# Hybrid trunk layer with pooling, state-space scan, gated projections and final norm

A Trainium2 kernel in Tile, and a series of changes to it. Each change is traced through the code, then its result is given.

The kernel runs a list of matmul steps: weight chunks are loaded by the sync queue, split into float32r high and low parts, and multiplied on the tensor engine into PSUM banks that `post` callbacks drain. Each step's `pre` callbacks bring in other work, such as loading, transposing and squaring the input `x` or computing `rstd`. The state-space branch `ssm()` is a generator placed in `bg` and advanced one yield at a time between steps, while its intermediates pass through DRAM tiles such as `L_d`, `K_d` and `g_d`. Short-lived tiles share 11 slots of `st_p`, activations 32 slots of `s_p`, and large tiles two slots of `q_p`. Dependencies follow the order in which the code issues accesses, and `store` delays an output DMA by a counted number of `emit` calls.

## The inputs

The reference program's inputs, by name, type and shape:

~~~text
x: float32 [1, 1024, 2048]
p: float32 [1, 1, 1024, 256]
norm_gain: float32 [1, 2048]
w_in: float32 [1, 2048, 4096]
w_pool: float32 [1, 4, 256, 256]
pool_scale: float32 [1, 1024]
a_re: float32 [1, 64, 64]
a_im: float32 [1, 64, 64]
log_dt: float32 [1, 64]
b_re: float32 [1, 64, 64, 16]
b_im: float32 [1, 64, 64, 16]
c_re: float32 [1, 64, 16, 64]
c_im: float32 [1, 64, 16, 64]
d_skip: float32 [1, 1024]
w_glu: float32 [1, 1024, 2048]
w_out: float32 [1, 2048, 2048]
w_ple: float32 [1, 256, 2048]
w_ple_gate: float32 [1, 2048, 2048]
final_gain: float32 [2048]
~~~

## The kernel

This version passes the check below. Parts that the changes do not touch are left out, as marked.

~~~python
from contextlib import ExitStack
import concourse.bass as bass
import concourse.tile as tile
from concourse import mybir
from concourse._compat import with_exitstack
from concourse.masks import make_identity
F32 = mybir.dt.float32
F32R = mybir.dt.float32r
I32 = mybir.dt.int32
AF = mybir.ActivationFunctionType
ALU = mybir.AluOpType
PSUM = bass.MemoryType.PSUM
DRAM = bass.MemoryType.DRAM
P = 128
L = 1024
HT = 512
D = 2048
KD = D // P
W = 1024
KW = W // P
G = 64
N = 64
C = 16
T = 8
NC = L // T
EPS = 1e-6
A_RE_MAX = -1e-4
MAGIC = 12582912.0
NAW = 4
LW = 1
S0 = 40
X0, X1, X2 = 4, 6, 12
NW = 6
@with_exitstack
def hybrid_trunk(ctx: ExitStack, tc: tile.TileContext, x, p, norm_gain, w_in, w_pool, pool_scale,
                 a_re, a_im, log_dt, b_re, b_im, c_re, c_im, d_skip, w_glu, w_out, w_ple,
                 w_ple_gate, final_gain, out):
    nc = tc.nc
    sp = nc.sync
    dve = nc.vector
    act = nc.scalar
    pool = nc.gpsimd
    pe = nc.tensor
    x = x[0]
    p = p[0, 0]
# ... lines 46 to 52 left out
    cst = ctx.enter_context(tc.tile_pool(name="cst", bufs=1))
    s_p = ctx.enter_context(tc.tile_pool(name="s_p", bufs=32))
    q_p = ctx.enter_context(tc.tile_pool(name="q_p", bufs=2))
    r_p = ctx.enter_context(tc.tile_pool(name="r_p", bufs=3))
    w_p = ctx.enter_context(tc.tile_pool(name="w_p", bufs=NW))
    st_p = ctx.enter_context(tc.tile_pool(name="st_p", bufs=11))
    mm_p = ctx.enter_context(tc.tile_pool(name="mm_p", bufs=4, space=PSUM))
    aux_p = ctx.enter_context(tc.tile_pool(name="aux_p", bufs=4, space=PSUM))
    dr = ctx.enter_context(tc.tile_pool(name="dr", bufs=1, space=DRAM))
    ctx.enter_context(tc.manual_schedule())
    xT_d = dr.tile([D, L], F32, name="xT_d")
    u_d = dr.tile([W, T, NC], F32, name="u_d")
    g_d = dr.tile([W, T, NC], F32, name="g_d")
    sg_d = dr.tile([W, L], F32, name="sg_d")
    pg_d = dr.tile([W, L], F32, name="pg_d")
    ya_d = dr.tile([W, L], F32, name="ya_d")
    h_d = dr.tile([D, L], F32, name="h_d")
    B_d = dr.tile([P, G, P], F32, name="B_d")
    L_d = dr.tile([P, G, P], F32, name="L_d")
    K_d = dr.tile([G * C * P + P], F32, name="K_d")
    def st(dt=F32, shape=(P, HT), name="st"):
        return st_p.tile(list(shape), dt, tag="st", name=name)
    def slot(name):
        return s_p.tile([P, 2, HT], F32R, tag="S", name=name)
    def aux(name="aux"):
        return aux_p.tile([P, HT], F32, tag="aux", name=name)
    def f(ap):
        return ap.bitcast(F32)
    def tt(eng, o, a, b, op):
        eng.tensor_tensor(out=o, in0=a, in1=b, op=op)
    def ts(eng, o, a, s1, op0, s2=None, op1=None):
        if op1 is None:
            eng.tensor_scalar(out=o, in0=a, scalar1=s1, scalar2=None, op0=op0)
        else:
            eng.tensor_scalar(out=o, in0=a, scalar1=s1, scalar2=s2, op0=op0, op1=op1)
    def stt(o, a, s, b, op0, op1):
        dve.scalar_tensor_tensor(out=o, in0=a, scalar=s, in1=b, op0=op0, op1=op1)
    ident = cst.tile([P, P], F32, name="ident")
    make_identity(nc, ident)
    ones = cst.tile([P, P], F32, name="ones")
    dve.memset(ones, 1.0)
    inv = cst.tile([P, 16], F32, name="inv")
    for i in range(16):
        pool.memset(inv[:, i:i + 1], 1.0 / (i + 1))
    sgn = cst.tile([P, 2], F32, name="sgn")
# ... lines 98 to 101 left out
    mhalf = cst.tile([P, 4], F32, name="mhalf")
    pool.memset(mhalf, -0.5)
    AR = cst.tile([P, 64], F32, name="AR")
    AI = cst.tile([P, 64], F32, name="AI")
    AR2 = cst.tile([P, 64], F32, name="AR2")
    AI2 = cst.tile([P, 64], F32, name="AI2")
    tA = cst.tile([P, 64], F32, name="tA")
    tB = cst.tile([P, 64], F32, name="tB")
    dT = cst.tile([16, G], F32, name="dT")
    parT = cst.tile([P, 40], F32, name="parT")
    mask = cst.tile([P, T], F32, name="mask")
# ... lines 113 to 116 left out
    rstd = cst.tile([P, L], F32, tag="rs", name="rstd")
    ssq = cst.tile([P, 2, 4, 9], F32, name="ssq")
    rs4 = cst.tile([P, 2, 4], F32, name="rs4")
    chunks = []
    steps = []
    def chunk(ap, nk):
        chunks.append({"ap": ap, "nk": nk, "raw": None, "last": None})
        return len(chunks) - 1
    def step(ch, kk, mats, pre=(), post=()):
        chunks[ch]["last"] = len(steps)
        steps.append({"ch": ch, "kk": kk, "mats": mats, "pre": list(pre), "post": list(post),
                      "w": None, "nw": 1, "dur": 1.28 * len(mats)})
    def wide_step(ch, mats, post=()):
        if ch is not None:
            chunks[ch]["last"] = len(steps)
        steps.append({"ch": ch, "kk": None, "mats": mats, "pre": [], "post": list(post),
                      "w": None, "nw": 0 if ch is None else 2, "dur": 0.64 * len(mats)})
# ... lines 134 to 137 left out
    late = []
    def store(o, i, n=1):
        late.append([n, o, i])
    def emit_stores(every=False):
        for e in list(late):
            e[0] -= 1
            if e[0] < 0 or every:
                late.remove(e)
                sp.dma_start(out=e[1], in_=e[2])
    def load(c):
        ch = chunks[c]
        ch["raw"] = r_p.tile([P, 4, P], F32, tag="raw", name="raw")
        o = ch["raw"][:, 0:ch["nk"]]
        if len(ch["ap"].shape) == 2:
            o = o.rearrange("p a c -> p (a c)")
        sp.dma_start(out=o, in_=ch["ap"])
    def split(s):
# ... lines 155 to 162 left out
        w = w_p.tile([P, 2, 2, P], F32R, tag="w", name="w")
# ... lines 164 to 166 left out
    def split_wide(raw):
        hi, lo = (w_p.tile([P, 2, 2, P], F32R, tag="w", name="w").rearrange(
            "p a b c -> p (a b c)") for _ in range(2))
        act.copy(out=hi, in_=raw)
        tt(dve, lo, raw, f(hi), ALU.subtract)
        return hi, lo
    def run_mats(s):
# ... lines 174 to 185 left out
        for key, ks, start, stop in sd["mats"]:
            if start:
                banks[key] = mm_p.tile([P, HT], F32, tag="mm", name="mm")
# ... lines 189 to 194 left out
    SA = 4
    state = {"split": 0, "load": 0}
    def emit_loads():
        while state["load"] < len(chunks):
            c = state["load"]
            if c >= 3 and chunks[c - 3]["last"] >= state["split"]:
                return
            load(c)
            state["load"] += 1
    def emit(s):
        emit_loads()
        emit_stores()
        while (state["split"] <= min(s + SA, len(steps) - 1)
               and sum(d["nw"] for d in steps[s:state["split"] + 1]) <= NW):
            ch = steps[state["split"]]["ch"]
            if ch is not None and ch >= state["load"]:
                emit_loads()
                if ch >= state["load"]:
# ... lines 213 to 218 left out
        while clock[1] <= clock[0]:
            for g in list(bg):
                if next(g, "end") == "end":
                    bg.remove(g)
            clock[1] += 2.56
        run_mats(s)
# ... lines 225 to 228 left out
    def block(wap, ks, halves, akey, bkey, post):
        n = len(ks)
        for c0 in range(0, n, 4):
            nk = min(4, n - c0)
            ch = chunk(wap[:, c0:c0 + nk], nk)
            for kk in range(0, nk, 2):
                k = c0 + kk
                mats = [((bkey, h), [(akey(ks[k + i]), h) for i in range(2)], k == 0, k + 2 == n)
                        for h in halves]
                last = k + 2 == n
                step(ch, kk, mats, post=[(lambda h=h: post(h)) for h in halves] if last else ())
    xq = {}
    def x_load(h, j):
        def ld(o, c, n):
            sp.dma_start(out=o, in_=x[h * HT:(h + 1) * HT, c:c + n].rearrange(
                "(t q) c -> q t c", q=P))
        if h and j == 7:
            xq[h, j] = [st(name="xl").rearrange("p (t c) -> p t c", t=4) for _ in range(2)]
            for d in range(2):
                ld(xq[h, j][d], j * 256 + d * P, P)
            return
        if h:
            t = s_p.tile([P, 4, 256], F32, tag="S", name="xs")
        else:
            if j % 4 == 0:
                xq["t"] = q_p.tile([P, 4, 4, 256], F32, tag="Q", name="xq")
            t = xq["t"][:, j % 4]
        xq[h, j] = [t[:, :, 0:P], t[:, :, P:]]
        xq["w", h, j] = t
        ld(t, j * 256, 256)
    def x_proc(h, j):
        for d, xr in enumerate(xq[h, j]):
            k = 2 * j + d
            b = aux()
            for i in range(4):
                pe.transpose(b[:, i * P:(i + 1) * P], xr[:, i], ident)
            xt = st(name="xt")
            act.copy(out=xt, in_=b)
            sl = slot("hn")
            acts[("hn", k), h] = sl
            ts(dve, sl[:, 0], xt, parT[:, k:k + 1], ALU.mult)
            stt(sl[:, 1], xt, parT[:, k:k + 1], f(sl[:, 0]), ALU.mult, ALU.subtract)
            store(xT_d[k * P:(k + 1) * P, h * HT:(h + 1) * HT], xt, 2)
    def x_sq(h, j):
        junk = st(name="junk")
        xr = xq.pop((h, j))
        if h and j == 7:
            for i in range(4):
                for d in range(2):
                    act.activation(out=junk[:, 0:P], in_=xr[d][:, i], func=AF.Square,
                                   accum_out=ssq[:, h, i, j + d:j + d + 1])
            return
        w = xq.pop(("w", h, j))
        for i in range(4):
            act.activation(out=junk[:, 0:256], in_=w[:, i], func=AF.Square,
                           accum_out=ssq[:, h, i, j:j + 1])
    def x_rstd_a(h):
        dve.tensor_reduce(out=rs4[:, h], in_=ssq[:, h, :, 0:8 + h], axis=mybir.AxisListType.X, op=ALU.add)
        ts(dve, rs4[:, h], rs4[:, h], 1.0 / D, ALU.mult, EPS, ALU.add)
        tt(pool, rs4[:, h], rs4[:, h], mhalf, ALU.pow)
    def x_rstd_d(h):
        dg = st(name="dg")
        for i in range(4):
            ts(dve, dg[:, i * P:(i + 1) * P], ident, rs4[:, h, i:i + 1], ALU.mult)
        xq["dg", h] = dg
    def x_rstd_b(h):
        b = aux()
        dg = xq.pop(("dg", h))
        for i in range(4):
            pe.matmul(out=b[:, i * P:(i + 1) * P], lhsT=ones, rhs=dg[:, i * P:(i + 1) * P],
                      start=True, stop=True)
        act.copy(out=rstd[:, h * HT:(h + 1) * HT], in_=b)
    def rs(h):
        return rstd[:, h * HT:(h + 1) * HT]
    def u_post(mb):
        def post(h):
            o = st(name="u")
            b = banks.pop((("u", mb), h))
            tt(dve, o.rearrange("p (t k) -> p k t", t=T), b.rearrange("p (k t) -> p k t", t=T),
               rs(h).rearrange("p (k t) -> p k t", t=T), ALU.mult)
            store(u_d[mb * P:(mb + 1) * P, :, h * 64:(h + 1) * 64],
                  o.rearrange("p (t k) -> p t k", t=T))
        return post
    def gate_post(nm, mb, dst):
        def post(h):
            b = banks.pop(((nm, mb), h))
            tt(dve, b, b, rs(h), ALU.mult)
            s = st(name="gs")
            act.activation(out=s, in_=b, func=AF.Sigmoid)
            tt(dve, s, s, b, ALU.mult)
            store(dst[mb * P:(mb + 1) * P, h * HT:(h + 1) * HT], s, 2)
        return post
    def hn_key(k):
        return ("hn", k)
    ALLK = list(range(KD))
    def in_cols(col):
        return w_in[:, :, col * P:(col + 1) * P]
    def u_raw(mb):
        o = xq["u", mb] = st(name="u")
        dve.tensor_copy(out=o.rearrange("p (t k) -> p k t", t=T),
                        in_=banks.pop((("u", mb), 0)).rearrange("p (k t) -> p k t", t=T))
    def u_scale(mb):
        o = xq.pop(("u", mb))
        ov = o.rearrange("p (t k) -> p t k", t=T)
        tt(dve, ov, ov, rs(0).rearrange("p (k t) -> p t k", t=T), ALU.mult)
        store(u_d[mb * P:(mb + 1) * P, :, 0:64], ov)
    NH = 4
    first = {}
    for h in range(2):
        for c0 in range(0, KD, 4):
            cols = [in_cols(16 + mb)[:, c0:c0 + 4] for mb in range(NH)]
            if c0 in (4, 8):
                chs = {(kk, mb): (c, kk) for mb in range(NH)
                       for c in [chunk(cols[mb], 4)] for kk in (0, 2)}
            else:
                chs = {(kk, mb): (chunk(cols[mb][:, kk:kk + 2], 2), 0) for kk in (0, 2)
                       for mb in range(NH)}
            for kk, mb in chs:
                k = c0 + kk
                first.setdefault((h, k // 2), len(steps))
                last = k + 2 == KD
                step(*chs[kk, mb], [((("u", mb), h), [(("hn", k), h), (("hn", k + 1), h)],
                                     k == 0, last)],
                     post=[lambda mb=mb, h=h: u_post(mb)(h) if h else u_raw(mb)] if last else ())
    for (h, j), at in first.items():
        at = max(1, at - X1)
        if h or j:
            steps[at]["pre"].append(lambda h=h, j=j: x_proc(h, j))
        steps[at + 1]["pre"].append(lambda h=h, j=j: x_sq(h, j))
        if h or j >= X0:
            steps[max(1, at - X2)]["pre"].append(lambda h=h, j=j: x_load(h, j))
    for h in range(2):
        at = first[h, 7] - 4
        steps[at]["pre"].append(lambda h=h: x_rstd_a(h))
        steps[at + 2]["pre"].append(lambda h=h: x_rstd_d(h))
        steps[at + 4]["pre"].append(lambda h=h: x_rstd_b(h))
    for mb in range(NH):
        steps[max(first[1, 0], first[0, 7] - X1 + 8) + mb]["pre"].append(lambda mb=mb: u_scale(mb))
    for mb in range(NH, KW):
        block(in_cols(16 + mb), ALLK, (0, 1), hn_key, ("u", mb), u_post(mb))
    pr = {}
    def wait(n):
        for _ in range(n):
            yield
    def both(*gens):
        gens = list(gens)
        while gens:
            gens = [g for g in gens if next(g, "end") != "end"]
            yield
    def ss_prep():
        qa = q_p.tile([P, 4096], F32, tag="Q", name="qa")
        qb = q_p.tile([P, 4096], F32, tag="Q", name="qb")
        PR = qa[:, 0:576].rearrange("p (i g) -> p i g", i=9)
        PI = qa[:, 576:1152].rearrange("p (i g) -> p i g", i=9)
        tmp = qa[:, 1152:2176].rearrange("p (i g) -> p i g", i=16)
        big = qa[:, 2176:3200]
        M1, M2, L1, L2 = (qb[:, i * 1024:(i + 1) * 1024] for i in range(4))
        pr.update(PR=PR, PI=PI, M1=M1.rearrange("p (g c) -> p g c", c=C),
                  M2=M2.rearrange("p (g c) -> p g c", c=C),
                  L1=L1.rearrange("p (g c) -> p g c", c=C),
                  L2=L2.rearrange("p (g c) -> p g c", c=C), qa=qa, qb=qb)
        na = st(name="na")
        nav = na[0:64, 0:256].rearrange("g (r j n) -> g r j n", r=2, j=2)
        for j in range(2):
            sp.dma_start(out=nav[:, 0, j], in_=a_re[0])
            sp.dma_start(out=nav[:, 1, j], in_=a_im[0])
        sp.dma_start(out=na[0:64, 256:272], in_=d_skip[0].rearrange("(g c) -> g c", c=C))
        sp.dma_start(out=tmp[:, 0], in_=log_dt[0].partition_broadcast(P))
        nb = qb[0:64, 0:2048].rearrange("g (q c) -> g q c", c=C)
        for r, src in enumerate((b_re, b_im)):
            sp.dma_start(out=qb[0:64, r * 1024:(r + 1) * 1024],
                         in_=src[0].rearrange("g n c -> g (n c)"))
        yield from wait(NAW)
        b = aux()
        for r in range(2):
            pe.transpose(b[:, r * 64:(r + 1) * 64], na[0:64, r * 128:(r + 1) * 128],
                         ident[0:64, 0:64])
        pe.transpose(b[0:16, 128:192], na[0:64, 256:272], ident[0:64, 0:64])
        LR, LI, DT, MG, AN, K_, R_, E_, S_, CO, QR, QI, X1, X2 = (tmp[:, i] for i in range(1, 15))
        dve.tensor_copy(out=dT, in_=b[0:16, 128:192])
        ts(dve, LR, b[:, 0:64], A_RE_MAX, ALU.min)
        dve.tensor_copy(out=LI, in_=b[:, 64:128])
        def exp(o, a):
            ts(pool, R_, a, -87.0, ALU.max, 88.0, ALU.min)
            ts(pool, K_, R_, 1.4426950408889634, ALU.mult, MAGIC, ALU.add)
            ts(pool, K_, K_, MAGIC, ALU.subtract)
            for v in (-0.693359375, 2.12194440e-4):
                ts(pool, E_, K_, v, ALU.mult)
                tt(pool, R_, R_, E_, ALU.add)
            c = [1.0, 1.0, 1 / 2, 1 / 6, 1 / 24, 1 / 120, 1 / 720, 1 / 5040]
            ts(pool, E_, R_, c[7], ALU.mult)
            for i in range(6, 0, -1):
                ts(pool, E_, E_, c[i], ALU.add)
                tt(pool, E_, E_, R_, ALU.mult)
            ts(pool, K_, K_, 127.0, ALU.add, 8388608.0, ALU.mult)
            pool.tensor_copy(out=S_.bitcast(I32), in_=K_)
            ts(pool, E_, E_, 1.0, ALU.add)
            tt(pool, o, E_, S_, ALU.mult)
        tt(pool, X1, LR, LR, ALU.mult)
        tt(pool, X2, LI, LI, ALU.mult)
        tt(pool, X1, X1, X2, ALU.add)
        exp(DT, tmp[:, 0])
        yield from wait(4)
        for j in range(2):
            b = aux()
            for c in range(8):
                pe.transpose(b[:, c * 64:(c + 1) * 64], nb[:, :, 8 * j + c], ident[0:64, 0:64])
            bv = b.rearrange("p (c g) -> p g c", c=8)
            sl = slice(8 * j, 8 * j + 8)
            act.copy(out=pr["L1"][:, :, sl], in_=bv)
            dve.tensor_copy(out=pr["L2"][0:64, :, sl], in_=bv[64:128])
            dve.tensor_copy(out=pr["L2"][64:128, :, sl], in_=bv[0:64])
            yield
        dve.reciprocal(out=X1, in_=X1)
        tt(pool, X2, LR, DT, ALU.mult)
        exp(MG, X2)
        yield from wait(4)
        tt(pool, AN, LI, DT, ALU.mult)
        ts(pool, K_, AN, 0.15915494309189535, ALU.mult, MAGIC, ALU.add)
        ts(pool, K_, K_, MAGIC, ALU.subtract)
        for v in (-6.28125, -0.0019350051879882812, -3.019915981956753e-07):
            ts(pool, E_, K_, v, ALU.mult)
            tt(pool, AN, AN, E_, ALU.add)
        ts(pool, AN, AN, 3.1415925, ALU.min, -3.1415925, ALU.max)
        yield from wait(2)
        act.activation(out=S_, in_=AN, func=AF.Sin)
        act.activation(out=CO, in_=AN, func=AF.Sin, scale=0.5)
        tt(pool, CO, CO, CO, ALU.mult)
        ts(pool, CO, CO, -2.0, ALU.mult, 1.0, ALU.add)
        tt(pool, PR[:, 7], MG, CO, ALU.mult)
        tt(pool, PI[:, 7], MG, S_, ALU.mult)
        pool.memset(PR[:, 8], 1.0)
        pool.memset(PI[:, 8], 0.0)
        ts(pool, E_, PR[:, 7], -1.0, ALU.add)
        tt(pool, QR, E_, LR, ALU.mult)
        tt(pool, X2, PI[:, 7], LI, ALU.mult)
        tt(pool, QR, QR, X2, ALU.add)
        tt(pool, QR, QR, X1, ALU.mult)
        tt(pool, QI, PI[:, 7], LR, ALU.mult)
        tt(pool, X2, E_, LI, ALU.mult)
        tt(pool, QI, QI, X2, ALU.subtract)
        tt(pool, QI, QI, X1, ALU.mult)
        for lo, n in ((7, 1), (6, 2), (4, 4)):
            src = slice(8 - n, 8)
            dst = slice(8 - 2 * n, 8 - n)
            ar = PR[:, 8 - n:9 - n].to_broadcast([P, n, 64])
            ai = PI[:, 8 - n:9 - n].to_broadcast([P, n, 64])
            o1 = big[:, 0:n * 64].rearrange("p (i g) -> p i g", i=n)
            tt(pool, PR[:, dst], PR[:, src], ar, ALU.mult)
            tt(pool, o1, PI[:, src], ai, ALU.mult)
            tt(pool, PR[:, dst], PR[:, dst], o1, ALU.subtract)
# ... lines 480 to 495 left out
        def bc(v):
            return v.unsqueeze(2).to_broadcast([P, G, C])
# ... lines 498 to 504 left out
        tt(pool, pr["M2"], pr["M2"], bt, ALU.add)
        yield from wait(14)
    def bc4(v, g0):
        return v[:, g0:g0 + 4].unsqueeze(2).to_broadcast([P, 4, T, C])
    def pw(v, g0, i0):
        return v[:, i0:i0 + T, g0:g0 + 4].rearrange("p i g -> p g i").unsqueeze(3).to_broadcast(
            [P, 4, T, C])
# ... lines 512 to 534 left out
    def ss_l():
# ... lines 536 to 541 left out
        for q in range(5):
            cur = None
            if q < 4:
                cn = st(name="cn")
                for j in range(2):
                    rows = slice((2 * q + j) * P, (2 * q + j + 1) * P)
                    for i, s in enumerate((cr, ci, cr)):
                        sp.dma_start(out=cn[:, j * 192 + i * 64:j * 192 + (i + 1) * 64],
                                     in_=s[rows])
                cur = q, cn
            if prev:
                qp, cn = prev
                b = aux()
                for j in range(2):
                    for i in range(2):
                        pe.transpose(b[:, (i * 2 + j) * P:(i * 2 + j + 1) * P],
                                     cn[:, j * 192 + i * 64:j * 192 + i * 64 + P], ident)
                gs = slice(16 * qp, 16 * qp + 16)
                ts(dve, pr["L1"][:, gs], b[:, 0:256].rearrange("p (g c) -> p g c", c=C),
                   sgn[:, 1:2], ALU.mult)
                ts(dve, pr["L2"][:, gs], b[:, 256:512].rearrange("p (g c) -> p g c", c=C),
                   -1.0, ALU.mult)
            prev = cur
# ... lines 565 to 567 left out
        for g0 in range(0, G + 4, 4):
            cur = None
            if g0 < G:
                m = st(name="lm")
                w = st(name="lw")
                mv = m.rearrange("p (g i c) -> p g i c", g=4, i=T)
                wv = w.rearrange("p (g i c) -> p g i c", g=4, i=T)
                tt(dve, mv, bc4(pr["L1"], g0), pw(pr["PR"], g0, 1), ALU.mult)
                tt(pool, wv, bc4(pr["L2"], g0), pw(pr["PI"], g0, 1), ALU.mult)
                tt(pool, m, m, w, ALU.add)
                cur = g0, m, w
            if prev:
                gp, m, w = prev
                b = aux()
                for i in range(4):
                    pe.matmul(out=b[0:16, i * P:(i + 1) * P], lhsT=pr["M1"][:, gp + i],
                              rhs=m[:, i * P:(i + 1) * P], start=True, stop=True)
                lo = st(name="lo")
                act.copy(out=lo.rearrange("p (g c i) -> p g i c", g=4, i=T),
                         in_=m.rearrange("p (g i c) -> p g i c", g=4, i=T))
                store(L_d[:, gp:gp + 4], lo.rearrange("p (g m) -> p g m", g=4))
                del m, lo
                yield
                o = st(name="ko")
                ov = o[0:16].rearrange("p (g m) -> p g m", g=4)
                wk = w[0:16, 0:64].rearrange("p (g c) -> p g c", g=4)
                act.copy(out=o[0:16], in_=b[0:16])
                tt(dve, wk, ident[0:16, 0:16].unsqueeze(1).to_broadcast([16, 4, 16]),
                   dT[:, gp:gp + 4].unsqueeze(2).to_broadcast([16, 4, 16]), ALU.mult)
                tt(dve, ov[:, :, 112:128], ov[:, :, 112:128], wk, ALU.add)
                store(K_d[0:G * C * P].rearrange("(g c m) -> c g m", c=C, m=P)[:, gp:gp + 4], ov)
            prev = cur
            yield from wait(LW)
    V = {}
    def u_rows(dst, g0):
        sp.dma_start(out=dst.rearrange("p (g k) -> p g k", g=4),
                     in_=u_d.rearrange("(g c) t k -> (c t) g k", c=C)[:, g0:g0 + 4])
    def ss_v():
        for i in range(2):
            V[i] = q_p.tile([P, 64, 64], F32, tag="Q", name="V")
        tiles = {}
        def ld(g0):
            if g0 < G:
                bt = st(name="vb")
                ut = st(name="vu")
                sp.dma_start(out=bt.rearrange("p (g m) -> p g m", g=4), in_=B_d[:, g0:g0 + 4])
                u_rows(ut, g0)
                tiles[g0] = bt, ut
        ld(0)
        yield
        ld(4)
        yield
        for g0 in range(0, G, 4):
            ld(g0 + 8)
            bt, ut = tiles.pop(g0)
            b = aux()
            for i in range(4):
                pe.matmul(out=b[:, i * P:(i + 1) * P], lhsT=bt[:, i * P:(i + 1) * P],
                          rhs=ut[:, i * P:(i + 1) * P], start=True, stop=True)
            n = 0
            bv = b.rearrange("p (c e k) -> p c e k", c=2, e=2)
            for e in range(2):
                for r in range(2):
                    for hf in range(2):
                        o = V[hf][e * 64:e * 64 + 64, :, r * 32 + g0 // 2:r * 32 + g0 // 2 + 2]
                        i = bv[r * 64:r * 64 + 64, :, e, hf * 64:hf * 64 + 64]
                        if n % 2:
                            dve.tensor_copy(out=o.rearrange("p k c -> p c k"), in_=i)
                        else:
                            act.copy(out=o.rearrange("p k c -> p c k"), in_=i)
                        n += 1
            yield
    def cmul(eng, cur, prev, ar, ai, t1, t2):
# ... lines 641 to 645 left out
        tt(eng, t2.rearrange(a, r=2), sw, ai.rearrange(a, r=2), ALU.mult)
        tt(eng, cur, cur, t1, ALU.add)
        tt(eng, cur, cur, t2, ALU.add)
    def bulk(eng, cur, prev):
        n = cur.shape[1]
        t1 = st(name="t1")[:, 0:n * 64].rearrange("p (k c) -> p k c", c=64)
        t2 = st(name="t2")[:, 0:n * 64].rearrange("p (k c) -> p k c", c=64)
        cmul(eng, cur, prev, AR.unsqueeze(1).to_broadcast([P, n, 64]),
             AI.unsqueeze(1).to_broadcast([P, n, 64]), t1, t2)
    def ss_scan():
        for j in range(8):
            v = V[j // 4][:, (j % 4) * 16:(j % 4) * 16 + 16]
            bulk(pool if j % 2 else dve, v[:, 1::2], v[:, 0::2])
            yield
        yield
        for k in range(3, NC, 2):
            prev = V[(k - 2) // 64][:, (k - 2) % 64]
            cur = V[k // 64][:, k % 64]
            cmul(dve, cur, prev, AR2, AI2, tA, tB)
            if k % 16 == 15:
                a = k - 15
                v = V[a // 64]
                a %= 64
                if a:
                    bulk(pool, v[:, a:a + 16:2], v[:, a - 1:a + 14:2])
                else:
                    bulk(pool, v[:, 2:16:2], v[:, 1:14:2])
                    if k > 64:
                        bulk(pool, v[:, 0:1], V[0][:, 63:64])
            if k % 4 == 3:
                yield
        yield
    def ss_y():
        tiles = {}
        def ld(g0):
            if g0 >= G:
                return
            ttl, ut, lt = (st(name=nm) for nm in ("yt", "yu", "yl"))
            kr = K_d[g0 * C * P:]
            sp.dma_start(out=ttl.rearrange("p (g m) -> p g m", g=4),
                         in_=bass.AP(tensor=kr.tensor, offset=kr.offset,
                                     ap=[[C, P], [C * P, 4], [1, P]]))
            u_rows(ut, g0)
            sp.dma_start(out=lt.rearrange("p (g m) -> p g m", g=4), in_=L_d[:, g0:g0 + 4])
            tiles[g0] = [lt, ttl, ut]
        def mask_t(g0):
            if g0 >= G:
                return
            tm = st(name="ytm")
            tt(pool, tm.rearrange("p (g c i) -> p g i c", g=4, i=T),
               tiles[g0][1].rearrange("p (g i c) -> p g i c", g=4, i=T),
               mask.unsqueeze(1).unsqueeze(3).to_broadcast([P, 4, T, C]), ALU.mult)
            tiles[g0][1] = tm
        def shift(g0):
            if g0 >= G:
                return
            sv = st(name="ys")
            tiles[g0].append(sv)
            sv = sv.rearrange("p (c e k) -> p e c k", c=2, e=2)
            c = g0 // 2
            n = 0
            for e in range(2):
                dve.memset(sv[:, e, :, 0:1], 0.0)
                for r in range(2):
                    for hf in range(2):
                        w = 64 - hf
                        o = sv[r * 64:r * 64 + 64, e, :, hf * 64 + 1:hf * 64 + 1 + w]
                        i = V[hf][e * 64:e * 64 + 64, 0:w, r * 32 + c:r * 32 + c + 2]
                        i = i.rearrange("p k c -> p c k")
                        if n % 2:
                            dve.tensor_copy(out=o, in_=i)
                        else:
                            act.copy(out=o, in_=i)
                        n += 1
        ld(0)
        yield
        ld(4)
        shift(0)
        yield
        mask_t(0)
        yield
        c0 = 1.5957691216057308
        for g0 in range(0, G, 4):
            lt, ttl, ut, sv = tiles.pop(g0)
            b = aux()
            for i in range(4):
                o = b[:, i * P:(i + 1) * P]
                pe.matmul(out=o, lhsT=ttl[:, i * P:(i + 1) * P], rhs=ut[:, i * P:(i + 1) * P],
                          start=True, stop=False)
                pe.matmul(out=o, lhsT=lt[:, i * P:(i + 1) * P], rhs=sv[:, i * P:(i + 1) * P],
                          start=False, stop=True)
            del lt, ttl, ut, sv
            shift(g0 + 4)
            q = st(name="yq")
            act.activation(out=q, in_=b, func=AF.Square)
            ts(dve, q, q, c0 * 0.044715, ALU.mult, c0, ALU.add)
            tt(dve, q, q, b, ALU.mult)
            act.activation(out=q, in_=q, func=AF.Sigmoid)
            tt(dve, q, q, b, ALU.mult)
            store(g_d.rearrange("(g c) t k -> (c t) g k", c=C)[:, g0:g0 + 4],
                  q.rearrange("p (g k) -> p g k", g=4))
            del q
            yield
            mask_t(g0 + 4)
            ld(g0 + 8)
            yield
    def ssm():
        yield from ss_prep()
        yield from both(ss_b(), ss_l())
        yield
        yield from ss_v()
        yield from ss_scan()
        yield from ss_y()
    steps[S0]["pre"].append(lambda: bg.append(ssm()))
    for mb in range(KW):
        block(in_cols(24 + mb), ALLK, (0, 1), hn_key, ("sg", mb), gate_post("sg", mb, sg_d))
    for mb in range(KW):
        block(in_cols(8 + mb), ALLK, (0, 1), hn_key, ("pg", mb), gate_post("pg", mb, pg_d))
    pw_t = {}
    def pool_start(gi):
        pw_t["f", gi] = q_p.tile([P, 4, L], F32, tag="Q", name="pf")
    def v_post(mb):
        def post(h):
            if ("f", mb // 2) not in pw_t:
                pool_start(mb // 2)
            b = banks.pop((("pi", mb), h))
            v = pw_t["f", mb // 2][:, mb % 2, h * HT:(h + 1) * HT]
            tt(dve, v, b, rs(h), ALU.mult)
        return post
    def pool_win(gi, m):
# ... lines 776 to 781 left out
        while sh < w:
            dst = ft[:, 2 + i % 2]
            tt(pool, dst[:, sh:], src[:, sh:], src[:, :L - sh], ALU.add)
            pool.tensor_copy(out=dst[:, 0:sh], in_=src[:, 0:sh])
            src = dst
# ... lines 787 to 794 left out
        if m == 0:
            pw_t["r", gi] = q_p.tile([P, 2, 2, L], F32R, tag="Q", name="pd")
# ... lines 797 to 804 left out
    def pg_load(mb):
        for h in range(2):
            pgt[mb, h] = st(name="pgt")
            sp.dma_start(out=pgt[mb, h], in_=pg_d[mb * P:(mb + 1) * P, h * HT:(h + 1) * HT])
    def ya_post(mb):
        def post(h):
            b = banks.pop((("pm", mb), h))
            g = pgt.pop((mb, h))
            stt(g, b, parT[:, 32 + mb:33 + mb], g, ALU.mult, ALU.mult)
            store(ya_d[mb * P:(mb + 1) * P, h * HT:(h + 1) * HT], g)
        return post
    def in_block(mb, halves=(0, 1)):
        block(in_cols(mb), ALLK, halves, hn_key, ("pi", mb), v_post(mb))
        if 1 in halves:
            steps[-1]["post"].append(lambda: bg.append(pool_win(mb // 2, mb % 2)))
    def pool_mm(gi):
        for m in range(2):
            mb = 2 * gi + m
            s0 = len(steps)
            wv = w_pool[gi].rearrange("(k q) c -> q k c", q=P)[:, :, m * P:(m + 1) * P]
            block(wv, [2 * gi, 2 * gi + 1], (0, 1), lambda k: ("pd", k), ("pm", mb), ya_post(mb))
            steps[s0 - 1]["pre"].append(lambda mb=mb: pg_load(mb))
# ... lines 827 to 842 left out
    def gT_load(ct, h):
        t = st(name="gt")
        sp.dma_start(out=t.rearrange("p (t k) -> p t k", t=T),
                     in_=g_d[ct * P:(ct + 1) * P, :, h * 64:(h + 1) * 64])
        ygt[ct, h] = t
    def gT_split(ct, h):
        t = ygt.pop((ct, h)).rearrange("p (t k) -> p t k", t=T)[:, ::-1]
        sl = slot("g")
        acts[("g", ct), h] = sl
        hi = sl[:, 0].rearrange("p (k t) -> p t k", t=T)
        lo = sl[:, 1].rearrange("p (k t) -> p t k", t=T)
        act.copy(out=hi, in_=t)
        tt(dve, lo, t, f(hi), ALU.subtract)
    def glu_post_b(j):
        def post(h):
            b = banks.pop((("gb", j), h))
            s = st(name="sb")
            act.activation(out=s, in_=b, func=AF.Sigmoid)
            tt(pool, s, s, ygt.pop(("sg", j, h)), ALU.mult)
            ygt["s", j, h] = s
        return post
    def glu_post_a(j):
        def post(h):
            a = banks.pop((("ga", j), h))
            s = ygt.pop(("s", j, h))
            tt(dve, s, a, s, ALU.mult)
            sl = slot("yb")
            acts[("yb", j), h] = sl
            act.copy(out=sl[:, 0], in_=s)
            tt(dve, sl[:, 1], s, f(sl[:, 0]), ALU.subtract)
        return post
    def sg_load(j, h):
        ygt["sg", j, h] = st(name="sgt")
        sp.dma_start(out=ygt["sg", j, h], in_=sg_d[j * P:(j + 1) * P, h * HT:(h + 1) * HT])
    GK = list(range(KW))
    def glu(j, halves):
        s0 = len(steps)
        block(w_glu[:, :, W + j * P:W + (j + 1) * P], GK, halves, lambda k: ("g", k), ("gb", j),
              glu_post_b(j))
        block(w_glu[:, :, j * P:(j + 1) * P], GK, halves, lambda k: ("g", k), ("ga", j),
              glu_post_a(j))
        for h in halves:
            steps[s0]["pre"].append(lambda h=h: sg_load(j, h))
# ... lines 886 to 900 left out
    def ya_load(ct, h):
        yat[ct, h] = st(name="yat")
        sp.dma_start(out=yat[ct, h], in_=ya_d[ct * P:(ct + 1) * P, h * HT:(h + 1) * HT])
    def ya_split(ct, h):
        t = yat.pop((ct, h))
        if h == 0:
            if ct % 4 == 0:
                yat["q", ct // 4] = q_p.tile([P, 4, 2, HT], F32R, tag="Q", name="yaq")
# ... lines 909 to 918 left out
    def xt_load(mb, h):
        xtl[mb, h] = st(name="xtl")
        sp.dma_start(out=xtl[mb, h], in_=xT_d[mb * P:(mb + 1) * P, h * HT:(h + 1) * HT])
    def h_post(mb):
        def post(h):
            b = banks.pop((("h", mb), h))
            t = xtl.pop((mb, h))
            tt(dve, t, b, t, ALU.add)
            store(h_d[mb * P:(mb + 1) * P, h * HT:(h + 1) * HT], t)
        return post
    YK = [("ya", k) for k in range(KW)] + [("yb", k) for k in range(KW)]
    def o_block(mb, halves):
        block(w_out[:, :, mb * P:(mb + 1) * P], YK, halves, lambda k: k, ("h", mb), h_post(mb))
        for h in halves:
            steps[-3]["pre"].append(lambda h=h: xt_load(mb, h))
# ... lines 934 to 948 left out
    def h_load(k, h):
        hl[k, h] = st(name="hl")
        sp.dma_start(out=hl[k, h], in_=h_d[k * P:(k + 1) * P, h * HT:(h + 1) * HT])
    def h_split(k, h):
        t = hl.pop((k, h))
        sl = slot("h")
        acts[("h", k), h] = sl
        act.copy(out=sl[:, 0], in_=t)
        tt(dve, sl[:, 1], t, f(sl[:, 0]), ALU.subtract)
    def p_load(k, h):
        hl["p", k, h] = st(name="pl")
        sp.dma_start(out=hl["p", k, h].rearrange("q (t c) -> q t c", t=4),
                     in_=p[h * HT:(h + 1) * HT, k * P:(k + 1) * P].rearrange(
                         "(t q) c -> q t c", q=P))
# ... lines 963 to 972 left out
    o4 = cst.tile([P, 2, 4], F32, name="o4")
    CG = 4
    GW = D // CG
    def fg_load():
        t = cst.tile([P, L], F32, tag="rs", name="fg")
        sp.dma_start(out=t, in_=final_gain[0:L].partition_broadcast(P))
        fin["fg"] = [t[:, 0:GW], t[:, GW:]] + [st(name="fg") for _ in range(2)]
        for i in range(2):
            sp.dma_start(out=fin["fg"][2 + i],
                         in_=final_gain[L + i * GW:L + (i + 1) * GW].partition_broadcast(P))
    def nat(h, tb):
        return fin["nat", h][tb // 2][:, tb % 2]
    def hs_pre(k, h):
        hs = st(name="hs")
        a = acts[("h", k), h]
        tt(pool, hs, f(a[:, 0]), f(a[:, 1]), ALU.add)
        fin["hs", k, h] = hs
    def back(k, h):
        if k == 0:
            fin["nat", h] = [q_p.tile([P, 2, D], F32, tag="Q", name="nat") for _ in range(2)]
# ... lines 993 to 998 left out
    def back_copy(cg, h):
        for tb in range(4):
            o = nat(h, tb)[:, cg * GW:(cg + 1) * GW]
            if tb % 2:
                dve.tensor_copy(out=o, in_=fin["b"][tb])
            else:
                act.copy(out=o, in_=fin["b"][tb])
        del fin["b"]
    def sig(cg, h, tb):
        s = fin["s", tb] = st(name="sig")
        act.activation(out=s, in_=banks.pop(("dg", cg, h, tb)), func=AF.Sigmoid)
    def join(cg, h, tb):
        s = fin["s", tb]
        tt(dve, s, banks.pop(("dp", cg, h, tb)), s, ALU.mult)
        o = nat(h, tb)[:, cg * GW:(cg + 1) * GW]
        tt(dve, o, s, o, ALU.add)
    def squares(cg, h, tb):
        o = nat(h, tb)[:, cg * GW:(cg + 1) * GW]
        act.activation(out=fin.pop(("s", tb)), in_=o, func=AF.Square,
                       accum_out=ssq[:, h, tb, cg:cg + 1])
        if not (h and cg == CG - 1):
            tt(pool, o, o, fin["fg"][cg], ALU.mult)
    def norm(h, tb):
        r = o4[:, h, tb:tb + 1]
        dve.tensor_reduce(out=r, in_=ssq[:, h, tb, 0:CG], axis=mybir.AxisListType.X, op=ALU.add)
        ts(dve, r, r, 1.0 / D, ALU.mult, EPS, ALU.add)
        tt(pool, r, r, mhalf[:, 0:1], ALU.pow)
        return r
# ... lines 1027 to 1048 left out
    def wide(cg, h):
        return w_ple_gate[:, :, cg * GW:(cg + 1) * GW]
    def tok(tb):
        return slice(tb * P, (tb + 1) * P)
    def mm():
        return mm_p.tile([P, HT], F32, tag="mm", name="mm")
    def embed(cg, h):
        for k in range(2):
            wide_step(chunk(w_ple[:, k, cg * GW:(cg + 1) * GW], 4),
                      [(("dp", cg, h, tb), aux, (("p", k), h), tok(tb), None, k == 0, k == 1)
                       for tb in range(4)])
# ... lines 1060 to 1101 left out
    def wl_load(k):
        wl[k] = st(name="wlr")
        sp.dma_start(out=wl[k], in_=w_ple_gate[:, k, cg * GW:])
# ... lines 1105 to 1156 left out
_INS = ["x", "p", "norm_gain", "w_in", "w_pool", "pool_scale", "a_re", "a_im", "log_dt", "b_re",
        "b_im", "c_re", "c_im", "d_skip", "w_glu", "w_out", "w_ple", "w_ple_gate", "final_gain"]
_OUTS = [((1, 1024, 2048), "float32")]
def kernel(**inputs):
# ... lines 1161 to 1167 left out
    for name in _INS:
        a = _np.ascontiguousarray(inputs[name])
        arrays[f"in_{name}_dram"] = a
        args.append(nc.dram_tensor(f"in_{name}_dram", a.shape, _mybir.dt.from_np(a.dtype),
                                   kind="ExternalInput").ap())
    for i, (shape, dtype) in enumerate(_OUTS):
        dt = _mybir.dt.from_np(_np.dtype(dtype))
        args.append(nc.dram_tensor(f"out_{i}_dram", shape, dt, kind="ExternalOutput").ap())
# ... lines 1176 to 1181 left out
~~~

## The check

Each version is built for the chip and then run in the instruction-level simulator with its race detector on. The run must end, and the outputs must be finite and agree with the reference within bounds. A version can fail by a data race (a PSUM bank conflict among them), a semaphore race, a deadlock, NaN or inf, wrong values, a read of memory that it has not written, or a refusal by the build. The simulator fills memory that was never written with NaN and refuses most reads of bytes that still belong to an earlier tile. Tile gives a tile its slot at its first write; tiles of one tag take their slots in the order in which the code first writes them, while other ready work may be reordered; a deadlock over slots is found when the kernel is built.

## Change 1, to the kernel above

~~~diff
--- before.py
+++ after.py
@@ -27,7 +27,6 @@
 A_RE_MAX = -1e-4
 MAGIC = 12582912.0
 NAW = 4
-LW = 1
 S0 = 40
 X0, X1, X2 = 4, 6, 12
 NW = 6
@@ -311,11 +310,12 @@
         return post
     def gate_post(nm, mb, dst):
         def post(h):
+            a = st(name="ga")
             b = banks.pop(((nm, mb), h))
-            tt(dve, b, b, rs(h), ALU.mult)
+            tt(dve, a, b, rs(h), ALU.mult)
             s = st(name="gs")
-            act.activation(out=s, in_=b, func=AF.Sigmoid)
-            tt(dve, s, s, b, ALU.mult)
+            act.activation(out=s, in_=a, func=AF.Sigmoid)
+            tt(pool if nm == "sg" else dve, s, s, a, ALU.mult)
             store(dst[mb * P:(mb + 1) * P, h * HT:(h + 1) * HT], s, 2)
         return post
     def hn_key(k):
@@ -572,9 +572,12 @@
                 w = st(name="lw")
                 mv = m.rearrange("p (g i c) -> p g i c", g=4, i=T)
                 wv = w.rearrange("p (g i c) -> p g i c", g=4, i=T)
-                tt(dve, mv, bc4(pr["L1"], g0), pw(pr["PR"], g0, 1), ALU.mult)
+                tt(pool, mv, bc4(pr["L1"], g0), pw(pr["PR"], g0, 1), ALU.mult)
                 tt(pool, wv, bc4(pr["L2"], g0), pw(pr["PI"], g0, 1), ALU.mult)
                 tt(pool, m, m, w, ALU.add)
+                lo = st(name="lo")
+                pool.tensor_copy(out=lo.rearrange("p (g c i) -> p g i c", g=4, i=T), in_=mv)
+                store(L_d[:, g0:g0 + 4], lo.rearrange("p (g m) -> p g m", g=4), 2)
                 cur = g0, m, w
             if prev:
                 gp, m, w = prev
@@ -582,12 +585,6 @@
                 for i in range(4):
                     pe.matmul(out=b[0:16, i * P:(i + 1) * P], lhsT=pr["M1"][:, gp + i],
                               rhs=m[:, i * P:(i + 1) * P], start=True, stop=True)
-                lo = st(name="lo")
-                act.copy(out=lo.rearrange("p (g c i) -> p g i c", g=4, i=T),
-                         in_=m.rearrange("p (g i c) -> p g i c", g=4, i=T))
-                store(L_d[:, gp:gp + 4], lo.rearrange("p (g m) -> p g m", g=4))
-                del m, lo
-                yield
                 o = st(name="ko")
                 ov = o[0:16].rearrange("p (g m) -> p g m", g=4)
                 wk = w[0:16, 0:64].rearrange("p (g c) -> p g c", g=4)
@@ -597,7 +594,7 @@
                 tt(dve, ov[:, :, 112:128], ov[:, :, 112:128], wk, ALU.add)
                 store(K_d[0:G * C * P].rearrange("(g c m) -> c g m", c=C, m=P)[:, gp:gp + 4], ov)
             prev = cur
-            yield from wait(LW)
+            yield from wait(2)
     V = {}
     def u_rows(dst, g0):
         sp.dma_start(out=dst.rearrange("p (g k) -> p g k", g=4),
@@ -680,28 +677,25 @@
         def ld(g0):
             if g0 >= G:
                 return
-            ttl, ut, lt = (st(name=nm) for nm in ("yt", "yu", "yl"))
+            lt, ttl, ut, sv = (st(name=nm) for nm in ("yl", "yt", "yu", "ys"))
+            sp.dma_start(out=lt.rearrange("p (g m) -> p g m", g=4), in_=L_d[:, g0:g0 + 4])
             kr = K_d[g0 * C * P:]
             sp.dma_start(out=ttl.rearrange("p (g m) -> p g m", g=4),
                          in_=bass.AP(tensor=kr.tensor, offset=kr.offset,
                                      ap=[[C, P], [C * P, 4], [1, P]]))
             u_rows(ut, g0)
-            sp.dma_start(out=lt.rearrange("p (g m) -> p g m", g=4), in_=L_d[:, g0:g0 + 4])
-            tiles[g0] = [lt, ttl, ut]
+            tiles[g0] = lt, ttl, ut, sv
         def mask_t(g0):
-            if g0 >= G:
-                return
+            lt, tr, ut, sv = tiles[g0]
             tm = st(name="ytm")
             tt(pool, tm.rearrange("p (g c i) -> p g i c", g=4, i=T),
-               tiles[g0][1].rearrange("p (g i c) -> p g i c", g=4, i=T),
+               tr.rearrange("p (g i c) -> p g i c", g=4, i=T),
                mask.unsqueeze(1).unsqueeze(3).to_broadcast([P, 4, T, C]), ALU.mult)
-            tiles[g0][1] = tm
+            tiles[g0] = lt, tm, ut, sv
         def shift(g0):
             if g0 >= G:
                 return
-            sv = st(name="ys")
-            tiles[g0].append(sv)
-            sv = sv.rearrange("p (c e k) -> p e c k", c=2, e=2)
+            sv = tiles[g0][3].rearrange("p (c e k) -> p e c k", c=2, e=2)
             c = g0 // 2
             n = 0
             for e in range(2):
@@ -718,13 +712,10 @@
                             act.copy(out=o, in_=i)
                         n += 1
         ld(0)
-        yield
-        ld(4)
         shift(0)
         yield
         mask_t(0)
         yield
-        c0 = 1.5957691216057308
         for g0 in range(0, G, 4):
             lt, ttl, ut, sv = tiles.pop(g0)
             b = aux()
@@ -735,19 +726,20 @@
                 pe.matmul(out=o, lhsT=lt[:, i * P:(i + 1) * P], rhs=sv[:, i * P:(i + 1) * P],
                           start=False, stop=True)
             del lt, ttl, ut, sv
+            ld(g0 + 4)
             shift(g0 + 4)
             q = st(name="yq")
             act.activation(out=q, in_=b, func=AF.Square)
+            c0 = 1.5957691216057308
             ts(dve, q, q, c0 * 0.044715, ALU.mult, c0, ALU.add)
             tt(dve, q, q, b, ALU.mult)
             act.activation(out=q, in_=q, func=AF.Sigmoid)
             tt(dve, q, q, b, ALU.mult)
             store(g_d.rearrange("(g c) t k -> (c t) g k", c=C)[:, g0:g0 + 4],
                   q.rearrange("p (g k) -> p g k", g=4))
-            del q
-            yield
-            mask_t(g0 + 4)
-            ld(g0 + 8)
+            yield
+            if g0 + 4 < G:
+                mask_t(g0 + 4)
             yield
     def ssm():
         yield from ss_prep()
~~~

The change makes gate_post scale into a new st tile, moves the ss_l product and L_d copy to the Pool engine with a longer store delay, and has ss_y load one group ahead instead of two. Two things are to be checked: whether every first write into st_p's 11 slots can proceed without waiting on a later-queued release, and whether each L_d block holds the finished m before ss_y loads it.

In `gate_post`, `a` is first written by one `tt` and last read by another in the same call; only `s` outlives it. `a` lies in SBUF, so the Pool engine may read it; the Trainium skill's PSUM page bars that engine from PSUM.

Count a tile as open until its last access is issued. When `ss_l` writes `lo`, its open tiles are `m`, `w`, the previous pair, the previous `lo` and this one: six. The version it starts from also reaches six, with an older `ko` among them. Two posts add two `s` and one `a` to five open tiles: eight, which six plus two waiting `s` already made in that version; what `ss_b` holds beside them, in lines left out, is unchanged. In `ss_y`, `lt`, `ttl`, `ut`, `sv`, `q` and `tm` make six, against eight with two groups ahead. In these counts the peak does not rise above that of the version it starts from, which passes, so a deadlock over slots is unlikely.

`pool.tensor_copy` reads `mv` after `tt(pool, m, m, w, ALU.add)`, and that dependency is tracked. Sixteen passes cover 64 groups. Each store leaves on the third `emit`; `ss_v` and `ss_scan` lie between, so every `ss_y` load follows and waits for its store.

Verdict: it passes the check.

Result: the version passed the check.

## Change 2, on top of change 1

~~~diff
--- before.py
+++ after.py
@@ -26,9 +26,8 @@
 EPS = 1e-6
 A_RE_MAX = -1e-4
 MAGIC = 12582912.0
-NAW = 4
-S0 = 40
-X0, X1, X2 = 4, 6, 12
+S0 = 36
+X0, X1, X2 = 4, 6, 8
 NW = 6
 @with_exitstack
 def hybrid_trunk(ctx: ExitStack, tc: tile.TileContext, x, p, norm_gain, w_in, w_pool, pool_scale,
@@ -86,6 +85,10 @@
             eng.tensor_scalar(out=o, in0=a, scalar1=s1, scalar2=s2, op0=op0, op1=op1)
     def stt(o, a, s, b, op0, op1):
         dve.scalar_tensor_tensor(out=o, in0=a, scalar=s, in1=b, op0=op0, op1=op1)
+    par = st(name="par")[0:40, 0:P]
+    sp.dma_start(out=par[0:16], in_=norm_gain[0].rearrange("(k p) -> k p", p=P))
+    sp.dma_start(out=par[16:32], in_=final_gain.rearrange("(k p) -> k p", p=P))
+    sp.dma_start(out=par[32:40], in_=pool_scale[0].rearrange("(k p) -> k p", p=P))
     ident = cst.tile([P, P], F32, name="ident")
     make_identity(nc, ident)
     ones = cst.tile([P, P], F32, name="ones")
@@ -398,7 +401,9 @@
         for r, src in enumerate((b_re, b_im)):
             sp.dma_start(out=qb[0:64, r * 1024:(r + 1) * 1024],
                          in_=src[0].rearrange("g n c -> g (n c)"))
-        yield from wait(NAW)
+        yield
+        yield
+        yield
         b = aux()
         for r in range(2):
             pe.transpose(b[:, r * 64:(r + 1) * 64], na[0:64, r * 128:(r + 1) * 128],
@@ -408,6 +413,16 @@
         dve.tensor_copy(out=dT, in_=b[0:16, 128:192])
         ts(dve, LR, b[:, 0:64], A_RE_MAX, ALU.min)
         dve.tensor_copy(out=LI, in_=b[:, 64:128])
+        for j in range(2):
+            b = aux()
+            for c in range(8):
+                pe.transpose(b[:, c * 64:(c + 1) * 64], nb[:, :, 8 * j + c], ident[0:64, 0:64])
+            bv = b.rearrange("p (c g) -> p g c", c=8)
+            sl = slice(8 * j, 8 * j + 8)
+            act.copy(out=pr["L1"][:, :, sl], in_=bv)
+            dve.tensor_copy(out=pr["L2"][0:64, :, sl], in_=bv[64:128])
+            dve.tensor_copy(out=pr["L2"][64:128, :, sl], in_=bv[0:64])
+            yield
         def exp(o, a):
             ts(pool, R_, a, -87.0, ALU.max, 88.0, ALU.min)
             ts(pool, K_, R_, 1.4426950408889634, ALU.mult, MAGIC, ALU.add)
@@ -429,16 +444,6 @@
         tt(pool, X1, X1, X2, ALU.add)
         exp(DT, tmp[:, 0])
         yield from wait(4)
-        for j in range(2):
-            b = aux()
-            for c in range(8):
-                pe.transpose(b[:, c * 64:(c + 1) * 64], nb[:, :, 8 * j + c], ident[0:64, 0:64])
-            bv = b.rearrange("p (c g) -> p g c", c=8)
-            sl = slice(8 * j, 8 * j + 8)
-            act.copy(out=pr["L1"][:, :, sl], in_=bv)
-            dve.tensor_copy(out=pr["L2"][0:64, :, sl], in_=bv[64:128])
-            dve.tensor_copy(out=pr["L2"][64:128, :, sl], in_=bv[0:64])
-            yield
         dve.reciprocal(out=X1, in_=X1)
         tt(pool, X2, LR, DT, ALU.mult)
         exp(MG, X2)
~~~

The change starts ssm at step 36, shortens the x_load lead to 8, adds an early par load, replaces wait(NAW) with three yields, and moves the nb transposes ahead of exp. Two things are to be checked: whether st_p's 11 slots serve par, na and the x tiles without a circular wait, and whether pr["L1"] and pr["L2"] keep the transposed nb values until ss_prep reads them.

A first write into `st_p` can stick for want of a slot only if eleven tiles still have accesses ahead in the code. `par` is first written by three DMAs from inputs, which wait for no other tile. At steps 1 to 3, `x_proc(0, 1)` to `x_proc(0, 3)` leave six `xt`, and `x_sq` adds one `junk`: at most eight with `par`.

At step 36 or 37 `na` arrives. Open then are at most the `u` tile of `u_scale(3)`, four `xt` from `x_proc(1, 2)` and `x_proc(1, 3)`, one `junk` and `na`: seven. Three yields later the transposes finish with `na`. The two `xl` tiles come at step 46, after the `xt` stores of steps 42 and 43 have left. Nothing closes a circle.

`nb` is `qb[0:64, 0:2048]`; `L1` and `L2` are columns 2048 to 4095, so the transposes read and the copies write disjoint parts. Both passes of `j` together fill all 16 columns of `C`. `exp` works on slices of `tmp`, which is in `qa`, so it leaves them alone. `b` is rebound only after `dT`, `LR` and `LI` were copied from it. `ss_l` rewrites `L1` and `L2` only after `ss_prep` ends.

Verdict: it passes the check.

Result: the version passed the check.

## Change 3, on top of change 1

~~~diff
--- before.py
+++ after.py
@@ -429,16 +429,6 @@
         tt(pool, X1, X1, X2, ALU.add)
         exp(DT, tmp[:, 0])
         yield from wait(4)
-        for j in range(2):
-            b = aux()
-            for c in range(8):
-                pe.transpose(b[:, c * 64:(c + 1) * 64], nb[:, :, 8 * j + c], ident[0:64, 0:64])
-            bv = b.rearrange("p (c g) -> p g c", c=8)
-            sl = slice(8 * j, 8 * j + 8)
-            act.copy(out=pr["L1"][:, :, sl], in_=bv)
-            dve.tensor_copy(out=pr["L2"][0:64, :, sl], in_=bv[64:128])
-            dve.tensor_copy(out=pr["L2"][64:128, :, sl], in_=bv[0:64])
-            yield
         dve.reciprocal(out=X1, in_=X1)
         tt(pool, X2, LR, DT, ALU.mult)
         exp(MG, X2)
@@ -748,7 +738,7 @@
         yield from ss_v()
         yield from ss_scan()
         yield from ss_y()
-    steps[S0]["pre"].append(lambda: bg.append(ssm()))
+    steps[40]["pre"].append(lambda: bg.append(ssm()))
     for mb in range(KW):
         block(in_cols(24 + mb), ALLK, (0, 1), hn_key, ("sg", mb), gate_post("sg", mb, sg_d))
     for mb in range(KW):
~~~

The change deletes the ss_prep loop that transposes nb into pr["L1"] and pr["L2"], along with its yields, and writes the ssm start step as 40 instead of S0. Two things are to be checked: whether step 40 starts ssm() once q_p can give slots to qa and qb, and whether pr["L1"] and pr["L2"] are written from b_re and b_im before ss_prep reads them.

`S0` is 40 in the version it starts from, so `steps[40]` is the same step. The two `q_p` slots held the `xq` tiles of half 0, whose last readers are `x_sq(0, 3)` at step 4 and `x_sq(0, 7)` at step 23. The second half loads into `s_p` and `st_p`. Both slots are free for `qa` and `qb` at step 40, and the start is sound.

`L1` and `L2` are columns 2048 to 3071 and 3072 to 4095 of `qb`. The DMAs of `b_re` and `b_im` fill only `nb`, that is `qb[0:64, 0:2048]`. The deleted loop carried `nb` through the transposes, with `act.copy` into `pr["L1"]` and two `dve.tensor_copy` into `pr["L2"]`. The `ts` writes of `ss_l` into these views come too late, since `ssm` finishes `ss_prep` before it enters `both(ss_b(), ss_l())`.

When `ss_prep` reads the two views, those bytes of `qb` still belong to the `xq` tile that had the slot, and the read is refused. A chip would use old `x` values as the B matrix, so the harm is real.

Verdict: it reads memory that it has not written, or goes out of bounds.

Result: the version read memory that it had not written, or went out of bounds.

~~~text
RuntimeError: Attempt to read data for sbuf tensor qb_992 (id: 183) accessed memory that's potentially conflicting with
  - xq_242 (line 253, id: 49)
~~~

## Change 4, on top of change 2

~~~diff
--- before.py
+++ after.py
@@ -26,7 +26,6 @@
 EPS = 1e-6
 A_RE_MAX = -1e-4
 MAGIC = 12582912.0
-S0 = 36
 X0, X1, X2 = 4, 6, 8
 NW = 6
 @with_exitstack
@@ -85,10 +84,6 @@
             eng.tensor_scalar(out=o, in0=a, scalar1=s1, scalar2=s2, op0=op0, op1=op1)
     def stt(o, a, s, b, op0, op1):
         dve.scalar_tensor_tensor(out=o, in0=a, scalar=s, in1=b, op0=op0, op1=op1)
-    par = st(name="par")[0:40, 0:P]
-    sp.dma_start(out=par[0:16], in_=norm_gain[0].rearrange("(k p) -> k p", p=P))
-    sp.dma_start(out=par[16:32], in_=final_gain.rearrange("(k p) -> k p", p=P))
-    sp.dma_start(out=par[32:40], in_=pool_scale[0].rearrange("(k p) -> k p", p=P))
     ident = cst.tile([P, P], F32, name="ident")
     make_identity(nc, ident)
     ones = cst.tile([P, P], F32, name="ones")
@@ -241,29 +236,22 @@
                 step(ch, kk, mats, post=[(lambda h=h: post(h)) for h in halves] if last else ())
     xq = {}
     def x_load(h, j):
-        def ld(o, c, n):
-            sp.dma_start(out=o, in_=x[h * HT:(h + 1) * HT, c:c + n].rearrange(
-                "(t q) c -> q t c", q=P))
-        if h and j == 7:
-            xq[h, j] = [st(name="xl").rearrange("p (t c) -> p t c", t=4) for _ in range(2)]
-            for d in range(2):
-                ld(xq[h, j][d], j * 256 + d * P, P)
-            return
-        if h:
-            t = s_p.tile([P, 4, 256], F32, tag="S", name="xs")
+        if h and j < 6:
+            xq[h, j] = s_p.tile([P, 4, 256], F32, tag="S", name="xs")
         else:
-            if j % 4 == 0:
+            if j % 4 == 0 or (h and j == 6):
                 xq["t"] = q_p.tile([P, 4, 4, 256], F32, tag="Q", name="xq")
-            t = xq["t"][:, j % 4]
-        xq[h, j] = [t[:, :, 0:P], t[:, :, P:]]
-        xq["w", h, j] = t
-        ld(t, j * 256, 256)
+            xq[h, j] = xq["t"][:, j % 4]
+        sp.dma_start(out=xq[h, j],
+                     in_=x[h * HT:(h + 1) * HT, j * 256:(j + 1) * 256].rearrange(
+                         "(t q) c -> q t c", q=P))
     def x_proc(h, j):
-        for d, xr in enumerate(xq[h, j]):
+        xr = xq[h, j]
+        for d in range(2):
             k = 2 * j + d
             b = aux()
             for i in range(4):
-                pe.transpose(b[:, i * P:(i + 1) * P], xr[:, i], ident)
+                pe.transpose(b[:, i * P:(i + 1) * P], xr[:, i, d * P:(d + 1) * P], ident)
             xt = st(name="xt")
             act.copy(out=xt, in_=b)
             sl = slot("hn")
@@ -272,20 +260,13 @@
             stt(sl[:, 1], xt, parT[:, k:k + 1], f(sl[:, 0]), ALU.mult, ALU.subtract)
             store(xT_d[k * P:(k + 1) * P, h * HT:(h + 1) * HT], xt, 2)
     def x_sq(h, j):
+        xr = xq.pop((h, j))
         junk = st(name="junk")
-        xr = xq.pop((h, j))
-        if h and j == 7:
-            for i in range(4):
-                for d in range(2):
-                    act.activation(out=junk[:, 0:P], in_=xr[d][:, i], func=AF.Square,
-                                   accum_out=ssq[:, h, i, j + d:j + d + 1])
-            return
-        w = xq.pop(("w", h, j))
         for i in range(4):
-            act.activation(out=junk[:, 0:256], in_=w[:, i], func=AF.Square,
+            act.activation(out=junk[:, 0:256], in_=xr[:, i], func=AF.Square,
                            accum_out=ssq[:, h, i, j:j + 1])
     def x_rstd_a(h):
-        dve.tensor_reduce(out=rs4[:, h], in_=ssq[:, h, :, 0:8 + h], axis=mybir.AxisListType.X, op=ALU.add)
+        dve.tensor_reduce(out=rs4[:, h], in_=ssq[:, h], axis=mybir.AxisListType.X, op=ALU.add)
         ts(dve, rs4[:, h], rs4[:, h], 1.0 / D, ALU.mult, EPS, ALU.add)
         tt(pool, rs4[:, h], rs4[:, h], mhalf, ALU.pow)
     def x_rstd_d(h):
@@ -361,7 +342,7 @@
         if h or j >= X0:
             steps[max(1, at - X2)]["pre"].append(lambda h=h, j=j: x_load(h, j))
     for h in range(2):
-        at = first[h, 7] - 4
+        at = first[h, 7] - X1 + 3
         steps[at]["pre"].append(lambda h=h: x_rstd_a(h))
         steps[at + 2]["pre"].append(lambda h=h: x_rstd_d(h))
         steps[at + 4]["pre"].append(lambda h=h: x_rstd_b(h))
@@ -753,7 +734,7 @@
         yield from ss_v()
         yield from ss_scan()
         yield from ss_y()
-    steps[S0]["pre"].append(lambda: bg.append(ssm()))
+    steps[40]["pre"].append(lambda: bg.append(ssm()))
     for mb in range(KW):
         block(in_cols(24 + mb), ALLK, (0, 1), hn_key, ("sg", mb), gate_post("sg", mb, sg_d))
     for mb in range(KW):
~~~

The change loads second-half x blocks 6 and 7 into a Q tile, reduces all of ssq[:, h], schedules the rstd calls one step later, drops the early par load, and starts ssm at step 40. Two things are to be checked: whether every ssq column x_rstd_a reduces has been written, and whether q_p's two slots can serve that xq tile alongside qa and qb without a circular wait.

`ssq` is `[P, 2, 4, 9]`. `x_sq` now writes columns `j` = 0 to 7, while `in_=ssq[:, h]` reduces nine, so column 8 gets no value from it. `x_rstd_b(1)` also moves to step 61, behind the `rs(1)` read in step 60's `u_post(0)(1)`. Both could show only when a read executes; slots are settled at build, so the next fault is met first.

Tag `Q` has two slots. `ssm` joins `bg` at step 40. One-matrix steps last 1.28 and a `bg` pass 2.56, so one pass falls before step 42, and its DMAs into `tmp` and `qb` give `qa` and `qb` both slots. At step 42, `x_load(1, 6)` needs a third, for `xq`.

`qa` and `qb` stay in use until `ss_l` reads `pr["PR"]` and `pr["M1"]`, writing `lm` tiles of tag `st`. `ss_prep` yields at least 3+2+4+4+2+14 = 29 times first, so `lm` comes after `x_proc(1, 6)` writes `xt`, also `st`, at step 50. `lm` waits for `xt`, `xt` for transposes of `xq`, `xq` for a slot, and the slot for `lm`'s readers of `qa` and `qb`. The circle is closed.

Verdict: it deadlocks.

Result: the version deadlocked.

~~~text
DeadlockException: Deadlock detected!
Tile xq_1040 (needed by I-1041, InstDMACopy from kernel.py::245) is waiting for a slot of tag 'Q' of pool 'q_p' (bufs=2); all of that tag's slots are held by qa_989, qb_990.
If the tiles on a line above must be live at the same time, raise bufs= for their tag or give some of them another tag.
  line 1154, in kernel: with _tile.TileContext(nc) as tc:
~~~
